# A change to a kernel

A Trainium2 kernel in Tile. Each change is traced through the code before it is run; then its result is given, and at the end why.

## The inputs

From the reference program:

~~~python
D_MODEL = 1024
BATCH = 1
SEQ = 1024
DEPTH = 1
CHUNK = 64
PLE_DIM = 256
N_MIXERS = 3
LN_EPS = 1e-5
DEEPNORM_ALPHA = (2 * DEPTH) ** 0.25
DEEPNORM_BETA = (8 * DEPTH) ** -0.25
A_HEADS = 4
A_DK = D_MODEL // 8
A_DV = D_MODEL // 4
A_CONV = 4
B_HEADS = 4
B_DK = D_MODEL // 8
B_DV = D_MODEL // 4
B_RANK = 16
B_TAU = 16.0
C_EXPAND = 128
C_HEADS = D_MODEL // C_EXPAND
C_DV = D_MODEL // C_HEADS
N_EXPERTS = 16
N_GROUPS = 4
EXPERTS_PER_GROUP = N_EXPERTS // N_GROUPS
TOP_K = 2
D_EXPERT = D_MODEL // 2
N_A = (DEPTH + N_MIXERS - 1) // N_MIXERS
N_B = (DEPTH + N_MIXERS - 2) // N_MIXERS
N_C = DEPTH // N_MIXERS
A_PROJ = 2 * A_HEADS * A_DK + 2 * A_HEADS * A_DV + 2 * A_HEADS
B_PROJ = 2 * B_HEADS * B_DK + 2 * B_HEADS * B_DV + B_RANK
C_PROJ = 2 * C_HEADS * C_EXPAND + 2 * C_HEADS * C_DV
kernel_name = 'hybrid_mlstm_gla_hgrn2_moe_trunk'
~~~

The reference program's inputs, by name, type and shape:

~~~text
x: float32 [1, 1024, 1024]
p: float32 [1, 1, 1024, 256]
ln1_g: float32 [1, 1024]
ln1_b: float32 [1, 1024]
ln2_g: float32 [1, 1024]
ln2_b: float32 [1, 1024]
mlstm_w_in: float32 [1, 1024, 3080]
mlstm_conv: float32 [1, 4, 1024]
mlstm_gate_b: float32 [1, 8]
mlstm_norm_g: float32 [1, 1024]
mlstm_w_out: float32 [1, 1024, 1024]
gla_w_in: float32 [0, 1024, 3088]
gla_w_a2: float32 [0, 16, 512]
gla_b_a: float32 [0, 512]
gla_norm_g: float32 [0, 1024]
gla_w_out: float32 [0, 1024, 1024]
hgrn_w_in: float32 [0, 1024, 4096]
hgrn_lb: float32 [1, 1024]
hgrn_norm_g: float32 [0, 1024]
hgrn_w_out: float32 [0, 1024, 1024]
router_w: float32 [1024, 16]
router_b: float32 [16]
exp_w_gate: float32 [1, 16, 1024, 512]
exp_w_up: float32 [1, 16, 1024, 512]
exp_w_down: float32 [1, 16, 512, 1024]
ple_w_proj: float32 [1, 256, 1024]
ple_w_gate: float32 [1, 1024, 1024]
~~~

## The kernel

This version passes the check below. Parts that the changes do not touch are left out, as marked.

~~~python
import math
from contextlib import ExitStack
from functools import partial
import numpy as np
import concourse.bacc as bacc
import concourse.bass as bass
import concourse.tile as tile
from concourse import mybir
from concourse.bass_utils import run_bass_kernel_spmd
F32 = mybir.dt.float32
F32R = mybir.dt.float32r
BF = mybir.dt.bfloat16
# ... lines 13 to 16 left out
PSUM = bass.MemoryType.PSUM
DRAM = bass.MemoryType.DRAM
T = 1024
D = 1024
NT = T // 128
ND = D // 128
H = 4
DK = 128
DV = 256
NE = 16
DE = 512
NF = DE // 128
PLE = 256
EPS = 1e-5
ALPHA = 2.0 ** 0.25
KSCALE = DK ** -0.5
BIG = 1.0e38
NMINI = 8
OVER = 128 * NE + 64 * NMINI
NOVER = 16
ORDER = [r for p in zip(range(NMINI), range(NMINI, NE)) for r in p] + list(range(NE - NMINI, NMINI))
POOL_SHARE = 4
POOL_PHASE = 0
EARLY = 6
RATE = 2
THM = 5
# ... lines 43 to 48 stand in the diff
EG = 'GG'
EU = 'VG'
NPP = 0
PR = 300
PR1 = 200
ZB = 4
IAT = 1
TH = 1
TV = 1
ADG = 1
ZG = (1, 2, 3, 4, 5, 6, 7)
HS, HV, HG = 1024, 1024, 1024
NB = dict(xg=2, xt=2, ht=2, yo=2, e=2)
def trunk(ctx, tc, io, out):
    nc = tc.nc
    V, S, G, PE, SP = nc.vector, nc.scalar, nc.gpsimd, nc.tensor, nc.sync
    def pool(name, bufs=1, **kw):
        return tc.tile_pool(name=name, bufs=bufs, **kw)
    def f32(ap):
# ... lines 68 to 70 left out
    def split(hi, lo, src, eng=None):
        n = src.shape[-1]
        part = lambda a, i, w: a[..., i:i + w] if w < n else a
        eng = eng or V
        wh = HS if n == 2048 else n
        wl = (HV if eng is V else HG) if n == 2048 else n
        for i in range(0, n, wh):
            CONV[0] = S.activation(part(hi, i, wh), part(src, i, wh), AF.Copy)
        for i in range(0, n, wl):
            ins = eng.tensor_tensor(part(lo, i, wl), part(src, i, wl), part(f32(hi), i, wl), op=ALU.subtract)
        return ins
    def product(ps, terms, start=True, stop=True):
        n = len(terms)
        for i, (a, b) in enumerate(terms):
            ins = PE.matmul(ps, a, b, start=start and i == 0, stop=stop and i == n - 1)
        MM.append(ins.ins)
    const = ctx.enter_context(pool("const"))
    dram = ctx.enter_context(tc.tile_pool(name="dram", bufs=1, space=DRAM))
# ... lines 89 to 125 left out
    def routing_constants(p):
        s192 = p.tile([128, 1056], F32, name="s192", tag="wr", bufs=3)[:, :192]
        tk0 = p.tile([128, 1056], F32, name="tk0", tag="wr", bufs=3)[:, :2 * NT].rearrange("p (c i) -> p c i", c=NT)
        S.dma_start(c16, io["c16"].to_broadcast([128, 3, NE]))
        S.dma_start(pcol, io["pcol"])
        S.dma_start(s192, io["s192"].to_broadcast([128, 192]))
        S.dma_start(tk0, io["tokid"])
        S.dma_start(rb, io["rb"].to_broadcast([128, NE]))
# ... lines 134 to 141 left out
    with ExitStack() as pa:
        xpool = pa.enter_context(pool("xT"))
        wpool = pa.enter_context(pool("wA"))
        pmm = pa.enter_context(pool("pmm", bufs=3, space=PSUM))
        pr = ExitStack()
        rp = pr.enter_context(pool("rec", bufs=2, side="right"))
        psm = pr.enter_context(pool("psm", bufs=2, space=PSUM, side="right"))
        pnu = pr.enter_context(pool("pnu", bufs=2, space=PSUM, side="right"))
        puu = pr.enter_context(pool("puu", bufs=1, space=PSUM, side="right"))
# ... lines 151 to 153 left out
        XH = [xpool.tile([128, ND, 512], F32R, name=f"xh{i}") for i in range(2)]
        XL = [xpool.tile([128, ND, 512], F32R, name=f"xl{i}") for i in range(2)]
        def load_x(half, k2):
            raw = rp.tile([128, T], F32, name="xr", tag="qk", bufs=4)
            SP.dma_start(raw, io["xt"][half, k2])
            for k in (2 * k2, 2 * k2 + 1):
                split(XH[half][:, k], XL[half][:, k], raw[:, 512 * (k % 2):512 * (k % 2) + 512])
        def load_w(src, n):
            raw = wpool.tile([128, 1056], F32, name="wr", tag="wr", bufs=3)[:, :n]
            SP.dma_start(raw, src)
            hi = wpool.tile([128, 1056], F32R, name="wh", tag="wh", bufs=4)[:, :n]
            lo = wpool.tile([128, 1056], F32R, name="wl", tag="wl", bufs=4)[:, :n]
            split(hi, lo, raw)
            return hi, lo
        QK = {}
        def qk_units(*us, first=False):
            w, z = {}, {}
            for u in us:
                w[u] = [p.rearrange("p (k c) -> p k c", k=ND) for p in load_w(io["wqk"][u], ND * 128)]
                z[u] = rp.tile([128, T + 3], F32, name="z")
                G.memset(z[u][:, 0:3], 0.0)
            for half in range(2):
                ps = {u: pmm.tile([128, 512], F32, name="mm") for u in us}
                for k in range(ND):
                    if first and k % 2 == 0:
                        load_x(half, k // 2)
                    for u in us:
                        wh, wl = w[u]
                        product(ps[u], [(wh[:, k], XH[half][:, k]), (wh[:, k], XL[half][:, k]),
                                        (wl[:, k], XH[half][:, k])], k == 0, k == ND - 1)
                for u in us:
                    S.activation(z[u][:, 3 + 512 * half:515 + 512 * half], ps[u], AF.Copy)
            for u in us:
# ... lines 187 to 196 left out
        def vo_product(ps, w, t):
            half, o = divmod(t, 4)
            for k in range(ND):
                wh, wl = w[k // 4]
                xh = XH[half][:, k, 128 * o:128 * o + 128]
                xl = XL[half][:, k, 128 * o:128 * o + 128]
                product(ps, [(xh, wh[:, k % 4]), (xh, wl[:, k % 4]), (xl, wh[:, k % 4])],
                        k == 0, k == ND - 1)
        VH, VL = {}, {}
        zg = rp.tile([128, NT, 2 * H], F32, name="zg", bufs=1)
        def v_unit(h):
            n = 264 if h == 0 else 256
            w = vo_weights(io["wv0"] if h == 0 else io["wv"][h - 1], n)
            for t in range(NT):
                ps = pmm.tile([128, 512], F32, name="mm")
                vo_product(ps[:, :n], w, t)
                vh = rp.tile([128, 258], F32R, name="vh", bufs=9)
                vl = rp.tile([128, 258], F32R, name="vl", bufs=9)
                split(vh[:, :256], vl[:, :256], ps[:, :256])
                G.tensor_copy(vh[:, 256:258], onec[:, 0:2])
                G.tensor_copy(vl[:, 256:258], onec[:, 1:3])
                if h == 0:
                    V.tensor_copy(zg[:, t], ps[:, 256:264])
                VH[h, t], VL[h, t] = vh, vl
        def o_weights(h):
            return vo_weights(io["wo"][h], 256)
        def o_unit(h, w):
            for t in range(NT):
                ps = pmm.tile([128, 512], F32, name="mm")
                vo_product(ps[:, :256], w, t)
                sg = wpool.tile([128, 256], F32, name="sg", bufs=2)
                S.activation(sg, ps[:, :256], AF.Sigmoid)
                SP.dma_start(sig_d[t, :, h], sg)
# ... lines 230 to 233 left out
        def gates():
            V.tensor_tensor(zg, zg, gbias[:, None, :].to_broadcast([128, NT, 2 * H]), op=ALU.add)
# ... lines 236 to 245 left out
            mm = rp.tile([H, 3, NT], F32, name="mrow", bufs=1)
# ... lines 247 to 249 left out
            for c in range(NT):
                PE.matmul(pt[:H, c:c + 1], lf[:, c], onec[:, 0:1], start=True, stop=True)
            V.tensor_copy(mm[:, 1], pt[:H, :NT])
            br = [pmm.tile([128, 512], F32, name="mm") for _ in range(2)]
            for c in range(NT):
                o = br[c // 4][:H, 128 * (c % 4):128 * (c % 4) + 128]
                PE.matmul(o, li[:, c], ident, start=True, stop=False)
                PE.matmul(o, nlf[:, c], tri, start=False, stop=True)
            for c in range(NT):
# ... lines 259 to 261 left out
                V.tensor_tensor(mx[:, c + 1:c + 2], M[:, c, 127:128], mm[:, 1, c:c + 1], op=ALU.add)
            V.tensor_copy(mm[:, 0], mx[:, :NT])
            V.tensor_copy(mm[:, 2], M[:, :, 127])
            SP.dma_start(row_d[0], M.rearrange("h c j -> h (c j)"))
            wi = rp.tile([128, NT, 128], F32, name="wi", tag="wt", bufs=2)[:H]
            V.tensor_tensor(wi, mm[:, 0, :, None].to_broadcast([H, NT, 128]), M, op=ALU.subtract)
            S.activation(wi, wi, AF.Exp)
            SP.dma_start(row_d[1], wi.rearrange("h c j -> h (c j)"))
            pb = psm.tile([128, 128], F32, name="sm")
            for h in range(H):
                PE.matmul(pb[:, 24 * h:24 * h + 24], sel[:, h], mm.rearrange("h a c -> h (a c)"),
# ... lines 273 to 275 left out
            PE.matmul(pa_[:, :NT * H], tri, lf.rearrange("p c h -> p (c h)"), start=True, stop=True)
# ... lines 277 to 279 left out
            for c in range(NT):
                PE.transpose(pm[:, H * c:H * c + H], M[:, c], ident[:H, :H])
# ... lines 282 to 289 left out
        def rec(h):
            mb = rp.tile([128, NT, 128], F32, name="mb", bufs=1)
            SP.dma_start(mb.rearrange("p c j -> p (c j)"), row_d[0, h][None, :].to_broadcast([128, T]))
            wb = rp.tile([128, NT, 128], F32, name="wb", tag="wb", bufs=2)
            SP.dma_start(wb.rearrange("p c j -> p (c j)"), row_d[1, h][None, :].to_broadcast([128, T]))
# ... lines 295 to 302 left out
            for c in range(NT):
                cs = slice(128 * c, 128 * c + 128)
                qh, ql, kh, kl = small("qh"), small("ql"), small("kh"), small("kl")
                split(qh, ql, q[:, cs])
                split(kh, kl, kk[:, cs], G)
                st = psm.tile([128, 128], F32, name="sm")
                product(st, [(kh, qh), (kh, ql), (kl, qh)])
                P = rp.tile([128, 128], F32, name="P")
                V.scalar_tensor_tensor(P, st, KSCALE, wt[:, c], op0=ALU.mult, op1=ALU.mult)
                ph, pl = small("ph"), small("pl")
                split(ph, pl, P)
                vh, vl = VH[h, c], VL[h, c]
                nu = pnu.tile([128, 258], F32, name="nu")
                if c:
                    qs = rp.tile([128, 128], F32, name="qs")
                    G.tensor_tensor(qs, q[:, cs], wb[:, c], op=ALU.mult)
                    sh, sl = small("sh"), small("sl")
                    split(sh, sl, qs, G)
                    product(nu, [(sh, CH), (sh, CL), (sl, CH)], True, False)
                product(nu, [(ph, vh), (ph, vl), (pl, vh)], c == 0, True)
                nb = rp.tile([128, 256], F32, name="nb", bufs=3)
                S.activation(nb, nu[:, :256], AF.Copy)
                SP.dma_start(num_d[c, :, h], nb)
# ... lines 326 to 377 left out
        wo = pw.enter_context(pool("wout", side="right", reuse_waits="tile"))
        yp = pw.enter_context(pool("yp", side="right", reuse_waits="tile"))
        ptr = ctx.enter_context(pool("ptr2", bufs=3, space=PSUM, side="right", reuse_waits="tile"))
        pix = ctx.enter_context(pool("pix2", bufs=1, space=PSUM, side="right", reuse_waits="tile"))
# ... lines 382 to 391 left out
        V.tensor_tensor(rd, rd, flo, op=ALU.max)
        V.reciprocal(rd, rd)
        V.tensor_tensor(tmp, rd, rd, op=ALU.mult)
        V.tensor_tensor(tmp, tmp, ssq, op=ALU.mult)
        S.activation(tmp, tmp, AF.Sqrt, bias=epsc, scale=1.0 / DV)
        V.reciprocal(tmp, tmp)
        V.tensor_tensor(hs, rd, tmp, op=ALU.mult)
        WH, WL = [], []
# ... lines 400 to 413 left out
        def transposed(p, hi, lo, tagbase):
            res = [p.tile([128, ND, 128], F32R, name=f"{tagbase}{i}") for i in range(2)]
            def steps():
                for half in range(2):
                    for i, src in enumerate((hi, lo)):
                        pt = ptr.tile([128, 4, 128], F32R, name="tr")
                        for k in range(4):
                            kk = 4 * half + k
                            PE.transpose(pt[:, k], src[:, 128 * kk:128 * kk + 128], identr)
                        S.activation(res[i][:, 4 * half:4 * half + 4], f32(pt), AF.Copy)
                        yield
            return res, steps()
        def mixed(t, p):
            nm = yp.tile([128, H, DV], F32, name="nm")
            sg = yp.tile([128, H, DV], F32, name="sgm")
            SP.dma_start(nm, num_d[t])
            SP.dma_start(sg, sig_d[t])
            for h in range(H):
                V.scalar_tensor_tensor(nm[:, h], nm[:, h], hs[:, h, t:t + 1], sg[:, h],
                                       op0=ALU.mult, op1=ALU.mult)
            yh = yp.tile([128, D], F32R, name="yh")
            yl = yp.tile([128, D], F32R, name="yl")
            split(yh, yl, nm.rearrange("p h e -> p (h e)"), G)
            return transposed(p, yh, yl, "yt")
        o_unit(3, w3)
        yt, chain = mixed(0, yp)
        for _ in chain:
            pass
    W3 = (io["eg"], io["eu"], io["ed"])
    rawp = ctx.enter_context(pool("wraw", bufs=4, reuse_waits="tile"))
    def new_raw():
        return rawp.tile([128, 2048], F32, name="wraw")
    pmm = ctx.enter_context(pool("pmm2", bufs=4, space=PSUM, reuse_waits="tile"))
    HOME = {}
    def mt(shape, dt, name, tag=None, **kw):
        return HOME[tag or name].tile(shape, dt, name=name, tag=tag or name, **{"bufs": 2, **kw})
    def home(p, names):
        HOME.update({n: p for n in names.split()})
    pieces = [0]
    PIECES = {}
    def new_piece(kind):
        p = PIECES[kind]
# ... lines 456 to 458 left out
    def split_piece(raw, shape, into, eng=None):
        hi, lo = new_piece(into) if isinstance(into, int) else into
        pieces[0] += 1
        split(hi, lo, raw, eng or (G if pieces[0] % 4 == 0 else V))
# ... lines 463 to 465 left out
    def queue_piece(raw, shape, kind):
        hi, lo = new_piece(kind)
        pieces[0] += 1
        eng = G if pieces[0] % 4 == 0 else V
        left = [2]
# ... lines 471 to 474 left out
        for i in range(2):
            QUEUE.append(partial(chunk, slice(1024 * i, 1024 * i + 1024)))
# ... lines 477 to 486 left out
    def load_part(fetch, m, eng=None):
        res = []
        for half in range(2):
            shape = (4, 512) if m < 2 else (2, D)
            if fetch is None:
                res.append(split_piece(RAW[m, half], shape, m, eng and eng[half]))
            else:
                raw = new_raw()
                fetch(raw, m, half)
                res.append(queue_piece(raw, shape, m))
        return res
    def find_tokens(e, parts, nt=NT, p=None, pi=None):
        pi = pi or pix.tile([128, 512], F32, name="pi")
        new = p.tile if p else mt
        idx = [new([128, 1], I32, name="idx", bufs=3) for _ in parts]
        idf = new([128, 2, 2], F32, name="idf", bufs=1)
        for j, (a, b) in enumerate(parts):
            for c in range(nt):
                PE.matmul(pi[:b - a, 2 * j:2 * j + 2], e[:, c, a:b], tokid[:, c], start=c == 0, stop=c == nt - 1)
# ... lines 506 to 509 left out
    def gather_x(idx, n, rows=T):
        xg = mt([128, D], F32, name="xg")
        GATH[0] = G.indirect_dma_start(out=xg[:n], out_offset=None, in_=x1_d[:rows],
                                       in_offset=bass.IndirectOffsetOnAxis(ap=idx[:n, :1], axis=0))
        return xg, n
    def cut(xg, n):
        xh = mt([128, D], F32R, name="xh", bufs=1)
        xl = mt([128, D], F32R, name="xl", bufs=1)
        LAST[0] = split(xh[:n], xl[:n], xg[:n])
        return xh, xl
    def tr_full(res, hi, lo, nk, name):
        both = nk == NF and mt([128, 2, nk, 128], F32R, name=name)
        for i, src in enumerate((hi, lo)):
            dst = both[:, i] if both else mt([128, nk, 128], F32R, name=f"{name}{i}")
            res.append(dst)
            for q in range(nk // 4):
                pt = ptr.tile([128, 4, 128], F32R, name="tr")
                for k in range(4):
                    kk = 4 * q + k
                    PE.transpose(pt[:, k], src[:, 128 * kk:128 * kk + 128], identr)
                with tc.high_priority(offset=200):
# ... lines 531 to 534 left out
                yield
    def tr_mini(res, hi, lo, nk, name):
        dst = mt([128, nk, 128], F32R, name=name, bufs=1)
        res.append(dst)
        for q in range(nk // 4):
            pt = ptr.tile([128, 4, 128], F32R, name="tr")
            for k in range(4):
                kk = 4 * q + k
                for i, src in enumerate((hi, lo)):
                    PE.transpose(pt[:, k, 64 * i:64 * i + 64], src[:64, 128 * kk:128 * kk + 128],
                                 identr[:64, :64])
            with tc.high_priority(offset=200):
                (S.activation(dst[:, 4 * q:4 * q + 4], f32(pt), AF.Copy) if q % 2 == 0 else
                 V.tensor_copy(dst[:, 4 * q:4 * q + 4], f32(pt)))
            yield
    def first_full(res, x, w):
        ps = pmm.tile([128, 512], F32, name="mm")
        res.append(ps)
        xh, xl = x
        for k in range(ND):
            wh, wl = use(w[k // 4])
            product(ps, [(xh[:, k], wh[:, k % 4]), (xh[:, k], wl[:, k % 4]),
                         (xl[:, k], wh[:, k % 4])], k == 0, k == ND - 1)
            yield
    def first_mini(res, x, w, name):
        ps = pmm.tile([128, 512], F32, name="mm")
        for k in range(ND):
            wh, wl = use(w[k // 4])
            product(ps, [(x[0][:, k], wh[:, k % 4]), (x[0][:, k], wl[:, k % 4])], k == 0, k == ND - 1)
            if k == ND - 1:
                dst = mt([64, DE], F32, name=name, bufs=1)
                fold(ps, dst)
                res.append(dst)
            yield
    def part(f, *a):
        res = []
        return res, f(res, *a)
    def run(chain, n=NT * NE, also=None, first=0, every=1):
        for i, _ in zip(range(n), chain):
            tick()
            if also and i >= first and (i - first) % every == 0:
                next(also, None)
        if also:
            for _ in also:
                pass
    def now(chain):
        for _ in chain:
            pass
    def fold(ps, dst):
        t = mt([64, 512], F32, name="fold", bufs=1)
        S.activation(t, ps[64:], AF.Copy)
        V.tensor_tensor(dst, ps[:64], t, op=ALU.add)
# ... lines 587 to 593 left out
    def halves(sg, n):
        hb = mt([128, 2, DE], F32R, name="hh", bufs=1)
        hh, hl = hb[:, 0], hb[:, 1]
        split(hh[:n], hl[:n], sg[:n])
        return hh, hl
    def full_out(h, w, dst):
        hh, hl = h
        yo = mt([128, D], F32, name="yo")
        for n in range(2):
            ps = pmm.tile([128, 512], F32, name="mm")
            ns = slice(512 * n, 512 * n + 512)
            for k in range(NF):
                wh, wl = use(w[k // 2])
                product(ps, [(hh[:, k], wh[:, k % 2, ns]), (hh[:, k], wl[:, k % 2, ns]),
                             (hl[:, k], wh[:, k % 2, ns])], k == 0, k == NF - 1)
                if k == NF - 1:
                    S.activation(yo[:, ns], ps, AF.Copy)
                    if n:
                        dst(yo)
                yield
    def mini_out(h, w, dst):
        yo = mt([128, D], F32, name="yo")
        for n in range(2):
            ps = pmm.tile([128, 512], F32, name="mm")
            ns = slice(512 * n, 512 * n + 512)
            for k in range(NF):
                wh, wl = use(w[k // 2])
                product(ps, [(h[0][:, k], wh[:, k % 2, ns]), (h[0][:, k], wl[:, k % 2, ns])],
                        k == 0, k == NF - 1)
                if k == NF - 1:
                    fold(ps, yo[:64, ns])
                    if n:
                        dst(yo)
                yield
    LAST, GATH = [None], [None]
    FETCH, IDX, X, XM, WG, WU, WD, EM = ({} for _ in range(8))
    mini = lambda i: ORDER[i] < NMINI
    def fetcher(r):
        if r == 0:
            FETCH[0] = lambda raw, m, half: SP.dma_start(raw, W3[m][0, half])
            return
        ev = SP.value_load(rid[0:1, ORDER[r]:ORDER[r] + 1], min_val=0, max_val=NE - 1)
        def fetch(raw, m, half):
            SP.dma_start(raw, W3[m][bass.ds(ev, 1), half].rearrange("o p f -> (o p) f"))
# ... lines 638 to 645 left out
    def locate(r):
        idx = find_tokens(EM[r], [(0, 128), (128, 192)] if mini(r) else [(0, 128)])
        X[r] = gather_x(idx[0], 128)
        if mini(r):
            XM[r] = gather_x(idx[1], 64)
    def cut_rows(r):
        X[r] = cut(*X[r])
    def cut_mini(r):
        XM[r] = cut(*XM[r])
    def turn(r):
        parts, X[r] = X[r], []
        return tr_full(X[r], *parts, ND, "xt")
    def turn_mini(r):
        parts, XM[r] = XM[r], []
        return tr_mini(XM[r], *parts, ND, "xm")
    def extra_piece(src, kind):
        raw = new_raw()
        SP.dma_start(raw, src)
        return queue_piece(raw, (2, D), kind)
    def embed(ts):
        for t in ts:
            if t % 2 == 0:
                pbuf = new_raw().rearrange("p (a d) -> p a d", a=2)
            PP.append(pbuf[:, t % 2])
            for n in range(2):
                ns = slice(512 * n, 512 * n + 512)
                ps = pmm.tile([128, 512], F32, name="mm")
                for k in range(2):
                    ts = slice(128 * t, 128 * t + 128)
                    product(ps, [(pxt[0][:, k, ts], pwt[0][:, k, ns]), (pxt[0][:, k, ts], pwt[1][:, k, ns]),
                                 (pxt[1][:, k, ts], pwt[0][:, k, ns])], k == 0, k == 1)
                S.activation(PP[t][:, ns], ps, AF.Copy)
    PP = []
    pm_, pe_ = ExitStack(), ExitStack()
    with ExitStack() as pb_:
        sp = pb_.enter_context(pool("outs", reuse_waits="tile"))
        op = pb_.enter_context(pool("outp", bufs=2, reuse_waits="tile"))
        RW = sp.tile([128, ND, 2, NE], F32R, name="RW", bufs=1)
        RZ = sp.tile([128, ND, 2, NE], F32R, name="RZ", bufs=1)
        st2 = sp.tile([32, NE], F32, name="st2", bufs=1)
        S.dma_start(st2, io["st2"])
        gr = sp.tile([128, 2, ND, NE], F32, name="gr", bufs=1)
        ones = sp.tile([128, 128], F32, name="ones", bufs=1)
        cs = sp.tile([128, 2, NE], F32, name="cs", bufs=1)
        V.memset(ones, 1.0)
        for i in range(2):
            V.tensor_tensor(gr[:, i], rr, lncol[:, i, :, None].to_broadcast([128, ND, NE]), op=ALU.mult)
        split(RW[:, :, 0], RW[:, :, 1], gr[:, 0])
        V.tensor_copy(RZ[:, :, 0], f32(RW[:, :, 0]))
        V.memset(f32(RZ[:, :, 1]), 0.0)
        V.tensor_reduce(cs, gr.rearrange("p a k e -> p a e k"), axis=AX.X, op=ALU.add)
        pc = pix.tile([128, 512], F32, name="pi")
# ... lines 698 to 732 stand in the diff
                S.activation(z, z, AF.Identity, bias=mv[:, 3:4], scale=mv[:, 2:3])
                G.tensor_tensor(z, z, g1, op=ALU.mult)
                G.tensor_tensor(z, z, b1, op=ALU.add)
            else:
                V.scalar_tensor_tensor(z, z, mv[:, 0:1], g1, op0=ALU.subtract, op1=ALU.mult)
                V.scalar_tensor_tensor(z, z, mv[:, 2:3], b1, op0=ALU.mult, op1=ALU.add)
            return SP.dma_start(x1_d[128 * t:128 * t + 128], z)
        def logits(t):
            xt, turn = transposed(op, *ZX[t][1], "xt")
            yield from turn
            pl = pix.tile([128, 512], F32, name="pi")
            for k in range(ND):
                product(pl[:32, :128], [(RW[:, k].rearrange("p a e -> p (a e)"), xt[0][:, k]),
                                        (RZ[:, k].rearrange("p a e -> p (a e)"), xt[1][:, k])],
                        k == 0, k == ND - 1)
            with tc.high_priority(offset=PRZ):
                lt = sp.tile([32, 128], F32, name="lt", bufs=2)
                V.tensor_copy(lt, pl[:32, :128])
            yield
            PE.matmul(pl[:, 256:256 + NE], lt, st2, start=True, stop=True)
            mv, shift = MV[t]
            with tc.high_priority(offset=PRZ):
                V.scalar_tensor_tensor(LG[:, t], pl[:, 256:256 + NE], mv[:, 2:3], shift, op0=ALU.mult, op1=ALU.add)
            yield
        def select(c0, c1):
            n = c1 - c0
            tt = V.tensor_tensor
            tmp_ = lambda *sh: sp.tile([128, *sh], F32, name=f"sel{len(tmps)}_{n}", bufs=1 if n > 1 else 2)
# ... lines 761 to 765 left out
            over = lambda a, k: a[:, :, None].to_broadcast([128, n, k])
# ... lines 767 to 769 left out
            V.tensor_reduce(bm, lg, axis=AX.X, op=ALU.max)
            tt(sc, lg, over(bm, NE), op=ALU.subtract)
            S.activation(sc, sc, AF.Exp)
            V.tensor_reduce(sm, sc, axis=AX.X, op=ALU.add)
            V.reciprocal(sm, sm)
            rbb = rb[:, None, :].to_broadcast([128, n, NE])
# ... lines 776 to 791 left out
            def first_max(o, a, k, inv=False):
                V.tensor_reduce(bm, a, axis=AX.X, op=ALU.max)
                r = io16r[:, None, :k].to_broadcast([128, n, k])
# ... lines 795 to 799 left out
                V.tensor_reduce(bm, o, axis=AX.X, op=ALU.max)
                if n == 1:
                    V.tensor_scalar(o, o, bm, -BIG if inv else None, op0=ALU.is_lt if inv else ALU.is_equal,
                                    **(dict(op1=ALU.mult) if inv else {}))
                else:
                    tt(o, o, over(bm, k), op=ALU.is_lt if inv else ALU.is_equal)
                    if inv:
                        V.tensor_scalar(o, o, -BIG, None, op0=ALU.mult)
            first_max(t2, t1, 4, True)
            tt(s4, s4, flat(t2)[:, :, None].to_broadcast([128, n * 4, 4]), op=ALU.add)
            first_max(OH[:, 0, c0:c1], sl, NE)
            V.scalar_tensor_tensor(sl, OH[:, 0, c0:c1], -3.0 * BIG, sl, op0=ALU.mult, op1=ALU.add)
            first_max(OH[:, 1, c0:c1], sl, NE)
            tt(AB[:, :, c0:c1].rearrange("p e c -> p c e"), OH[:, 0, c0:c1], OH[:, 1, c0:c1], op=ALU.add)
        def first_tokens():
            ab = AB[:, 0, :EARLY]
            inc = sp.tile([128, EARLY], BF, name="inc")
            e = yp.tile([128, EARLY, 128], BF, name="e0", tag="sgm")
            p = pmm.tile([128, 512], F32, name="mm")
            V.tensor_tensor_scan(inc, RS[:, 0, :EARLY], ab, 0.0, op0=ALU.mult, op1=ALU.add)
# ... lines 820 to 825 stand in the diff
            for c in range(EARLY):
                V.tensor_scalar(e[:, c], slots1[:, :128], v[:, c:c + 1], None, op0=ALU.is_equal)
            V.tensor_scalar(skip, p[:, 8:9], 128.0, 128.0, op0=ALU.min, op1=ALU.subtract)
            yield
            idx = find_tokens(e, [(0, 128)], EARLY, sp, p[:, 16:32])[0]
# ... lines 831 to 887 stand in the diff
        wp = [pe_.enter_context(pool(f"moew{i}", side="right", reuse_waits="tile")) for i in range(2)]
# ... lines 889 to 904 stand in the diff
        used = [0, 0]
        def carve(*shape):
            n = math.prod(shape)
            j = 0 if used[0] + n <= D else 1
            v = space[j][:, used[j]:used[j] + n]
            used[j] += n
            assert used[j] <= D
            if len(shape) > 1:
                names = "abc"[:len(shape)]
                v = v.rearrange(f"p ({' '.join(names)}) -> p {' '.join(names)}", **dict(zip(names, shape)))
            return v
        r1 = lambda: carve(NE)
        tt = V.tensor_tensor
        flat = lambda a: a.rearrange("p a b -> p (a b)")
        over_e = lambda a: a[:, None, :].to_broadcast([128, NT, NE])
        rows = lambda a: a[:, :, None].to_broadcast([128, NE, NE])
        cols = lambda a: a[:, None, :].to_broadcast([128, NE, NE])
        def fetch(r, m):
            return load_part(FETCH[r], m)
        def out_full(r, h):
            b0 = first_slot(r)
            return full_out(h, WD[r], lambda yo: SP.dma_start(y_d[b0:b0 + 128], yo))
        def out_mini(r, h):
# ... lines 928 to 935 stand in the diff
        pp = pmm.tile([128, 512], F32, name="mm")
        cntp, prefp = pp[:, NT * NE:NT * NE + NE], pp[:, :NT * NE]
        PE.matmul(prefp, trb[:, 0], flat(AB), start=True, stop=False)
        PE.matmul(prefp, trb[:, 1], flat(incl), start=False, stop=True)
        PE.matmul(cntp, trb[:, 1], incl[:, :, NT - 1], start=True, stop=True)
        prefs = carve(NE, NT)
        pref = prefs.rearrange("p e c -> p c e")
        cnt, key, rank, cap, base, ob, idr, exc, osl, dlt, zero16 = (r1() for _ in range(11))
        big = carve(NE, NE)
        big2 = carve(NE, NE)
        V.tensor_copy(flat(prefs), prefp)
        V.tensor_scalar(prefs[:, 0, EARLY:], prefs[:, 0, EARLY:], skip, None, op0=ALU.subtract)
        V.scalar_tensor_tensor(val0, prefs[:, 0], 192.0, AB[:, 0], op0=ALU.is_lt, op1=ALU.mult)
        V.scalar_tensor_tensor(val0, prefs[:, 0], 1.0, val0, op0=ALU.add, op1=ALU.mult)
        with tc.high_priority(offset=PRE):
            eb = mt([128, NT, 64], BF, name="eb", tag="ht")
            for c in range(NT):
                V.tensor_scalar(eb[:, c], slots1[:, 128:192], val0[:, c:c + 1], None, op0=ALU.is_equal)
            XM[0] = gather_x(find_tokens(eb, [(0, 64)])[0], 64)
        V.scalar_tensor_tensor(key, cntp, 16.0, keyb, op0=ALU.mult, op1=ALU.add)
# ... lines 956 to 958 left out
        V.tensor_reduce(rank, big, axis=AX.X, op=ALU.add)
        V.tensor_scalar(cap, rank, float(NMINI), 64.0, op0=ALU.is_lt, op1=ALU.mult)
        tt(big2, cols(rank), rows(io16), op=ALU.is_equal)
        V.tensor_scalar(cap, cap, 128.0, None, op0=ALU.add)
# ... lines 963 to 965 left out
        V.tensor_reduce(idr, big2, axis=AX.X, op=ALU.add)
        V.scalar_tensor_tensor(v1, pref, 1.0, fit, op0=ALU.add, op1=ALU.mult)
# ... lines 968 to 970 left out
        both = lambda a: a[:, None].to_broadcast([128, 2, NT, NE])
# ... lines 972 to 974 left out
        V.tensor_reduce(rk, qk, axis=AX.X, op=ALU.add)
        V.tensor_reduce(va, pk, axis=AX.X, op=ALU.add)
        vk = pk.rearrange("p k c e -> p k (c e)").rearrange("p k (e c) -> p k e c", c=NT)
        for k in range(2):
            tt(vk[:, k], rk[:, k, None, :].to_broadcast([128, NE, NT]),
               io16[:, :, None].to_broadcast([128, NE, NT]), op=ALU.is_equal)
        for k in range(2):
            tt(vk[:, k], vk[:, k], va[:, k, None, :].to_broadcast([128, NE, NT]), op=ALU.mult)
        tt(val, vk[:, 0], vk[:, 1], op=ALU.add)
        V.tensor_scalar(base, rank, float(NMINI), 64.0, op0=ALU.min, op1=ALU.mult)
        V.scalar_tensor_tensor(base, rank, 128.0, base, op0=ALU.mult, op1=ALU.add)
# ... lines 986 to 989 left out
        tt(ob8, exc[:, :, None].to_broadcast([128, NE, 8]), thr[:, None, :].to_broadcast([128, NE, 8]),
           op=ALU.is_gt)
        V.tensor_reduce(ob, ob8, axis=AX.X, op=ALU.add)
        V.memset(zero16, 0.0)
        V.tensor_tensor_scan(oend, ob, zero16, 0.0, op0=ALU.add, op1=ALU.add)
        tt(obase, oend, ob, op=ALU.subtract)
        V.tensor_copy(trips, oend[:, NE - 1:NE])
        V.scalar_tensor_tensor(osl, obase, 128.0, cap, op0=ALU.mult, op1=ALU.subtract)
        V.tensor_scalar(osl, osl, float(OVER), None, op0=ALU.add)
# ... lines 999 to 1005 left out
        V.tensor_reduce(slf, qk, axis=AX.X, op=ALU.add)
# ... lines 1007 to 1009 left out
        V.tensor_reduce(wtk, qk, axis=AX.X, op=ALU.add)
        wsum = carve(NT)
        tt(wsum, wtk[:, 0], wtk[:, 1], op=ALU.add)
        V.tensor_scalar(wsum, wsum, ALPHA, None, op0=ALU.mult)
        V.reciprocal(wsum, wsum)
        tt(wtk, wtk, wsum[:, None, :].to_broadcast([128, 2, NT]), op=ALU.mult)
# ... lines 1016 to 1019 left out
        E = mybir.EngineType
        manual.enter_context(tc.manual_schedule(engines=MAN(E)))
        sg = silu(g[0], 128)
        u, chain = part(first_full, X[0], WU[0])
        run(chain)
        hf = halves(gated(sg, u[0], 128), 128)
        cut_mini(0)
        chain = turn_mini(0)
        now(chain)
        gm, chain = part(first_mini, XM[0], WG[0], "gs")
        run(chain, 4)
        fetcher(1)
        fetcher(2)
        ht, tchain = part(tr_full, *hf, NF, "ht")
        now(tchain)
        run(chain)
        WG[1] = fetch(1, 0)
        chain = out_full(0, ht)
        run(chain, 2)
        locate(1)
        mark(2)
        run(chain)
        sg = silu(gm[0], 64)
        um, chain = part(first_mini, XM[0], WU[0], "us")
        run(chain, 4)
        cut_rows(1)
        run(chain)
        WU[1] = fetch(1, 1)
        sg = gated(sg, um[0], 64)
        now(turn(1))
        hm = halves(sg, 64)
# ... lines 1051 to 1053 left out
        g, chain = part(first_full, X[1], WG[1])
        run(chain, 5)
        hmt, c2 = part(tr_mini, *hm, NF, "hm")
        now(c2)
        run(chain)
        sg = silu(g[0], 128)
        WG[2] = fetch(2, 0)
        run(out_mini(0, hmt))
        WD[1] = fetch(1, 2)
        for r in range(1, NE):
            if r + 2 < NE:
                fetcher(r + 2)
            u, chain = part(first_full, X[r], WU[r])
            run(chain, 2)
# ... lines 1068 to 1071 left out
            if r == 1:
                run(chain, also=turn(2), first=2)
                cut_mini(2)
            elif r < last and mini(r + 1):
                run(chain, also=turn_mini(r + 1), first=2, every=2)
            else:
                run(chain)
            hf = halves(gated(sg, u[0], 128), 128)
            if mini(r):
                sg = silu(gm[0], 64)
                um, chain = part(first_mini, XM[r], WU[r], "us")
                run(chain)
                sg = gated(sg, um[0], 64)
            if r < last:
                WU[r + 1] = fetch(r + 1, 1)
            else:
                WU[NE] = [extra_piece(io["pgw"][i], 1) for i in range(2)]
            ht, tchain = part(tr_full, *hf, NF, "ht")
            if r < last:
                g, chain = part(first_full, X[r + 1], WG[r + 1])
                if mini(r):
                    run(chain, 4)
                    now(tchain)
                    hm = halves(sg, 64)
                    if r + 2 < NE:
                        cut_rows(r + 2)
                    run(chain)
                elif r == 1:
                    run(chain, also=turn_mini(2), first=4, every=2)
                else:
                    run(chain)
                if r + 2 < NE and not mini(r + 1):
                    WG[r + 2] = fetch(r + 2, 0)
            now(tchain)
            if r < last:
                sg = silu(g[0], 128)
            if r < last and mini(r + 1):
                gm, chain = part(first_mini, XM[r + 1], WG[r + 1], "gs")
                run(chain, 4)
                if r + 2 < NE:
                    cut_rows(r + 2)
                run(chain)
                if r + 2 < NE:
                    WG[r + 2] = fetch(r + 2, 0)
            if r + 1 == last:
                pwt = extra_piece(io["ppw"], 0)
                pxt = extra_piece(io["pt"], 0)
            if r == last:
                raws = [new_raw() for _ in range(2)]
                for i in range(2):
                    SP.dma_start(raws[i], io["pgw"][2 + i])
            chain = out_full(r, ht)
            tx = turn(r + 2) if r + 2 < NE else iter(())
            if mini(r):
                run(chain, THM, also=None)
                hmt, c2 = part(tr_mini, *hm, NF, "hm")
                now(c2)
                run(chain, also=tx)
                chain = out_mini(r, hmt)
                run(chain, 4)
                if r + 2 < NE and mini(r + 2):
                    cut_mini(r + 2)
                run(chain)
            else:
                run(chain, 4)
                run(chain, also=tx)
            if r < last:
# ... lines 1139 to 1141 left out
        manual.close()
        with tc.If(n_over > 0), tc.For_i(0, n_over):
# ... lines 1144 to 1149 left out
            V.tensor_reduce(ef[:, 0:1], ohb[:, 0], axis=AX.X, op=ALU.add)
# ... lines 1151 to 1155 left out
            own = [(new_piece(2), new_raw()) for _ in range(2)]
            W = {}
            def fetch(m):
                for half in range(2):
                    G.indirect_dma_start(out=own[half][1], out_offset=None,
                                         in_=W3[m].rearrange("e i p f -> (e i p) f"),
                                         in_offset=bass.IndirectOffsetOnAxis(ap=wi[:, half:half + 1], axis=0))
            def parts(m):
                for half in range(2):
                    W[half] = split_piece(own[half][1], (4, 512) if m < 2 else (2, D), own[half][0], V)
# ... lines 1166 to 1172 left out
            for k in range(2):
                V.tensor_tensor(e2[:, k], slots1[:, None, :128].to_broadcast([128, NT, 128]),
                                svb[:, k, :, None].to_broadcast([128, NT, 128]), op=ALU.is_equal)
            V.tensor_tensor(e2[:, 0], e2[:, 0], e2[:, 1], op=ALU.add)
            idx = find_tokens(e2[:, 0], [(0, 128)])[0]
            x, chain = part(tr_full, *cut(*gather_x(idx, 128)), ND, "xt")
            now(chain)
            gu = []
            for m in range(2):
                parts(m)
                fetch(m + 1)
                now(first_full(gu, x, W))
            hf = halves(gated(silu(gu[0], 128), gu[1], 128), 128)
            parts(2)
            ht, chain = part(tr_full, *hf, NF, "ht")
            now(chain)
            hh, hl = ht
            for k in range(NF):
                wh, wl = W[k // 2]
                for n in range(2):
                    ns = slice(512 * n, 512 * n + 512)
                    product(gu[n], [(hh[:, k], wh[:, k % 2, ns]), (hh[:, k], wl[:, k % 2, ns]),
                                    (hl[:, k], wh[:, k % 2, ns])], k == 0, k == NF - 1)
# ... lines 1196 to 1198 left out
            G.indirect_dma_start(out=y_d, out_offset=bass.IndirectOffsetOnAxis(ap=wi[:, 2:3], axis=0),
# ... lines 1200 to 1202 left out
        pm_.close()
        op = pe_.enter_context(pool("fin", bufs=2, reuse_waits="tile"))
        AD = G if ADG else V
        def sums2(t):
            ts = slice(128 * t, 128 * t + 128)
            y = [op.tile([128, D], F32, name=f"y{k}") for k in range(2)]
            for k in range(2):
                G.indirect_dma_start(out=y[k], out_offset=None, in_=y_d,
                                     in_offset=bass.IndirectOffsetOnAxis(ap=slot[:, k, t:t + 1], axis=0))
            z = mt([128, D], F32, name="z", tag=("yo", "xg")[t % 2])
            (G if t in ZG else SP).dma_start(z, x1_d[ts])
            if t == 0:
                for a, n in (g2, "ln2_g"), (b2, "ln2_b"):
                    G.dma_start(a, io[n].to_broadcast([128, D]))
            for k in range(2):
                V.scalar_tensor_tensor(z, y[k], wtk[:, k, t:t + 1], z, op0=ALU.mult, op1=ALU.add)
            bs = mt([128, 2, 6], F32, name="bs")
            for n in range(2):
                V.bn_stats(bs[:, n], z[:, 512 * n:512 * n + 512])
            mv = mt([128, 4], F32, name="mv", bufs=3)
# ... lines 1223 to 1227 left out
        def norm2(t, z, mv):
            V.scalar_tensor_tensor(z, z, mv[:, 0:1], g2, op0=ALU.subtract, op1=ALU.mult)
            xh = mt([128, D], F32R, name="xh", bufs=1)
            xl = mt([128, D], F32R, name="xl", bufs=1)
# ... lines 1232 to 1256 left out
        with tc.high_priority(offset=PR):
# ... lines 1258 to 1261 left out
        with tc.high_priority(offset=PR):
            x2t = turn2(*x2)
        with tc.high_priority(offset=PR1):
            Z[1] = sums2(1)
            x2 = norm2(1, *Z[1])
        for t in range(NT):
# ... lines 1268 to 1275 left out
            for n in range(2):
                ns = slice(512 * n, 512 * n + 512)
                ps = pmm.tile([128, 512], F32, name="mm")
# ... lines 1279 to 1338 left out
def _build(nc, shapes):
    io = {n: nc.dram_tensor(n, s, F32, kind="ExternalInput").ap() for n, s in shapes.items()}
# ... lines 1341 to 1349 left out
~~~

## The check

Each version is built for the chip and then run in the instruction-level simulator with its race detector on. The run must end, and the outputs must be finite and agree with the reference within bounds. A version can fail by a data race, a semaphore race, a deadlock, NaN or inf, wrong values, a read of memory that it has not written, or a refusal by the build. The simulator fills memory that was never written with NaN and refuses most reads of bytes that still belong to an earlier tile. Tile gives a tile its slot at its first write; tiles of one tag take their slots in the order in which the code first writes them, while other ready work may be reordered; a deadlock over slots is found when the kernel is built. The race detector takes semaphore waits and drains, with what follows from them, as order. Queue order serves between TensorE's matmuls and transposes, except in the row-tile case below; on another engine it does not order a compute instruction's write after an earlier compute instruction's read, whatever the distance. It also counts as data races, when nothing orders them, two engines on one PSUM bank and 32-partition quadrant, reads included; two matmuls from different row tiles of one tiling mode into one bank and quadrant; and two Pool instructions in which different Q7 cores both read or both write the same 16 partitions, the cores being counted from each operand's start partition. A wait on an engine's compute instruction covers its earlier compute instructions. Most reads of SBUF or PSUM bytes last written under another tensor's name are refused, padding included.

## Change 1, to the kernel above

~~~diff
--- before.py
+++ after.py
@@ -43,6 +43,7 @@
 MAN = lambda E: {E.Activation, E.DVE, E.Pool}
 PRE = 300
 YS = 1
+TM = 0
 F1 = 1
 PRS = 1000
 PRZ = 200
@@ -698,35 +699,45 @@
         PE.matmul(pc[:, :2 * NE], ones, cs.rearrange("p a e -> p (a e)"), start=True, stop=True)
         V.tensor_copy(cs.rearrange("p a e -> p (a e)"), pc[:, :2 * NE])
         MV = {}
+        g1 = op.tile([128, D], F32, name="g1", bufs=1)
+        b1 = op.tile([128, D], F32, name="b1", bufs=1)
         def project(t, yt):
             yth, ytl = yt
+            last = t == NT - 1
             z = op.tile([128, D], F32, name="zres")
             xr = op.tile([128, D], F32, name="xres")
             SP.dma_start(xr, io["x"][128 * t:128 * t + 128])
-            bs = sp.tile([128, 2, 6], F32, name="bs", bufs=2)
             xh = op.tile([128, D], F32R, name="xh2")
             xl = op.tile([128, D], F32R, name="xl2")
+            bs = sp.tile([128, 2, 6], F32, name="bs", bufs=2)
             ZX[t] = z, (xh, xl)
-            for n in range(2):
+            ps = [pmm.tile([128, 512], F32, name="mm") for _ in range(2)]
+            PZ[t] = ps, xr, bs
+            for n, k in [(n, k) for k in range(ND) for n in range(2)] if last else [(n, k) for n in range(2) for k in range(ND)]:
                 ns = slice(512 * n, 512 * n + 512)
-                ps = pmm.tile([128, 512], F32, name="mm")
-                for k in range(ND):
-                    product(ps, [(yth[:, k], WH[k][:, ns]), (yth[:, k], WL[k][:, ns]),
-                                 (ytl[:, k], WH[k][:, ns])], k == 0, k == ND - 1)
-                    if k == ND - 1:
-                        with tc.high_priority(offset=PRZ):
-                            V.scalar_tensor_tensor(z[:, ns], xr[:, ns], ALPHA, ps, op0=ALU.mult, op1=ALU.add)
-                            split(xh[:, ns], xl[:, ns], z[:, ns], V if n or t == NT - 1 else G)
-                            V.bn_stats(bs[:, n], z[:, ns])
-                    yield
+                product(ps[n], [(yth[:, k], WH[k][:, ns]), (yth[:, k], WL[k][:, ns]),
+                                (ytl[:, k], WH[k][:, ns])], k == 0, k == ND - 1)
+                yield
+        def normed(t, n):
+            ns = slice(512 * n, 512 * n + 512)
+            z, (xh, xl) = ZX[t]
+            ps, xr, bs = PZ[t]
+            V.scalar_tensor_tensor(z[:, ns], xr[:, ns], ALPHA, ps[n], op0=ALU.mult, op1=ALU.add)
+            yield
+            split(xh[:, ns], xl[:, ns], z[:, ns], V if n or t == NT - 1 else G)
+            V.bn_stats(bs[:, n], z[:, ns])
+            yield
+        def stats(t):
             mv = sp.tile([128, 4], F32, name="mv", bufs=3)
-            V.bn_aggr(mv[:, 0:2], bs)
+            V.bn_aggr(mv[:, 0:2], PZ[t][2])
             S.activation(mv[:, 2:3], mv[:, 1:2], AF.Sqrt, bias=epsc)
+            yield
             V.reciprocal(mv[:, 2:3], mv[:, 2:3])
             V.scalar_tensor_tensor(mv[:, 3:4], mv[:, 0:1], -1.0, mv[:, 2:3], op0=ALU.mult, op1=ALU.mult)
             shift = sp.tile([128, NE], F32, name="shift", bufs=3)
             V.scalar_tensor_tensor(shift, cs[:, 0], mv[:, 3:4], cs[:, 1], op0=ALU.mult, op1=ALU.add)
             MV[t] = mv, shift
+            yield
         def store1(t, z):
             mv = MV[t][0]
             if t == NT - 1:
@@ -820,6 +831,7 @@
             PE.matmul(p[:, :EARLY], trb[:, 0], ab, start=True, stop=False)
             PE.matmul(p[:, :EARLY], trb[:, 1], inc, start=False, stop=True)
             PE.matmul(p[:, 8:9], trb[:, 1], inc[:, EARLY - 1:EARLY], start=True, stop=True)
+            yield
             v = val0[:, :EARLY]
             V.scalar_tensor_tensor(v, p[:, :EARLY], 128.0, ab, op0=ALU.is_lt, op1=ALU.mult)
             V.scalar_tensor_tensor(v, p[:, :EARLY], 1.0, v, op0=ALU.add, op1=ALU.mult)
@@ -831,57 +843,74 @@
             xg = op.tile([128, D], F32, name="xg0", tag="xres")
             GATH[0] = G.indirect_dma_start(out=xg, out_offset=None, in_=x1_d[:128 * EARLY],
                                            in_offset=bass.IndirectOffsetOnAxis(ap=idx, axis=0))
+            yield
             xh = op.tile([128, D], F32R, name="xh0", tag="xh2")
             xl = op.tile([128, D], F32R, name="xl0", tag="xl2")
             split(xh, xl, xg)
             X[0] = xh, xl
             yield
-        ZX, RAW = {}, {}
+        ZX, PZ, RAW = {}, {}, {}
+        E = mybir.EngineType
         manual = ExitStack()
-        manual.enter_context(tc.manual_schedule(engines={mybir.EngineType.PE}))
-        for t in range(NT):
+        manual.enter_context(tc.manual_schedule(engines={E.PE, E.Activation, E.DVE, E.Pool} if TM == 0 else {E.PE}))
+        for t in range(NT - 1):
+            if t == TM and t:
+                manual.close()
+                manual.enter_context(tc.manual_schedule(engines={E.PE, E.Activation, E.DVE, E.Pool}))
             chain = project(t, yt)
+            if t:
+                st = stats(t - 1)
+                next(st)
+            yt, ychain = mixed(t + 1, op)
+            if t:
+                next(st)
+                store1(t - 1, ZX[t - 1][0])
+            else:
+                for a, n in (g1, "ln1_g"), (b1, "ln1_b"):
+                    S.dma_start(a, io[n].to_broadcast([128, D]))
+            if t == 4:
+                for m in range(2):
+                    for half in range(2):
+                        RAW[m, half] = new_raw()
+                        SP.dma_start(RAW[m, half], W3[m][0, half])
             run(chain, 2)
-            fchain = None
             if t:
                 lchain = logits(t - 1)
                 run(lchain, 2)
                 run(chain, 2)
                 run(lchain, 2)
-                if t == EARLY + 1:
-                    run(chain, F1)
-                    fchain = first_tokens()
-                    with tc.high_priority(offset=PRE):
-                        next(fchain)
-                    run(chain, 3 - F1)
-                else:
-                    run(chain, 3)
+                run(chain, 3)
                 run(lchain, 1)
-                run(chain, 2)
+                run(chain, 1)
+                now(normed(t, 0))
+                run(chain, 1)
                 run(lchain, 1)
-                with tc.high_priority(offset=PRS):
-                    if t == 4:
-                        select(0, t)
-                    elif t > 4:
-                        select(t - 1, t)
-                if fchain:
-                    with tc.high_priority(offset=PRE):
-                        next(fchain)
-                store1(t - 1, ZX[t - 1][0])
-            if t == 0:
-                g1 = op.tile([128, D], F32, name="g1", bufs=1)
-                b1 = op.tile([128, D], F32, name="b1", bufs=1)
-                S.dma_start(g1, io["ln1_g"].to_broadcast([128, D]))
-                S.dma_start(b1, io["ln1_b"].to_broadcast([128, D]))
-            if t + 1 < NT:
-                yt, ychain = mixed(t + 1, op)
-                run(chain, NT * NE, ychain, YS)
-            if t == 4:
-                for m in range(2):
-                    for half in range(2):
-                        RAW[m, half] = new_raw()
-                        SP.dma_start(RAW[m, half], W3[m][0, half])
-            run(chain)
+                if t >= 4:
+                    select(t - 1 if t > 4 else 0, t)
+            else:
+                run(chain, 6)
+                now(normed(t, 0))
+            run(chain, NT * NE, ychain, YS)
+            if t < NT - 2:
+                now(normed(t, 1))
+        t = NT - 1
+        chain = project(t, yt)
+        fchain = first_tokens()
+        run(chain, 2)
+        next(fchain)
+        nchain = normed(t - 1, 1)
+        next(nchain)
+        next(fchain)
+        now(nchain)
+        lchain = logits(t - 1)
+        run(chain, 2)
+        run(lchain, 2)
+        run(chain, 2)
+        next(fchain)
+        now(stats(t - 1))
+        run(lchain, 2)
+        store1(t - 1, ZX[t - 1][0])
+        run(chain)
         pw.close()
         home(pe_.enter_context(pool("moe", side="right", reuse_waits="tile")),
              "xh xl xt0 xt1 ht sg hh yo idx idf ohb ef wi svb bs mv")
@@ -889,16 +918,37 @@
         PIECES[0] = wp
         home(pe_.enter_context(pool("moex", side="right", reuse_waits="tile")), "xg")
         fetcher(0)
-        lchain = logits(NT - 1)
-        now(turn(0))
         WG[0] = load_part(None, 0, eng=[dict(V=V, G=G)[c] for c in EG])
-        now(lchain)
-        select(NT - 1, NT)
-        store1(NT - 1, ZX[NT - 1][0])
+        next(fchain)
+        xchain = turn(0)
+        run(xchain, 3)
+        run(lchain, 1)
+        now(xchain)
+        nchain = [normed(t, n) for n in range(2)]
+        for _ in range(2):
+            for c in nchain:
+                next(c)
+        st = stats(t)
+        next(st)
+        g, gchain = part(first_full, X[0], WG[0])
+        run(gchain, 1)
+        run(lchain, 1)
+        next(st)
+        lchain = logits(t)
+        run(gchain, 1)
+        run(lchain, 2)
+        run(gchain, 1)
+        run(lchain, 2)
+        run(gchain, 1)
+        run(lchain, 1)
+        run(gchain, 1)
+        run(lchain, 1)
+        store1(t, ZX[t][0])
+        select(t - 1, NT)
     with pe_:
+        home(pe_.enter_context(pool("moem", reuse_waits="tile")), "xm hm gs us fold e")
         wp = [pe_.enter_context(pool(f"moew{i}", reuse_waits="tile")) for i in range(2, 6)]
-        PIECES[1], PIECES[2] = wp[:2], wp[2:]
-        home(pm_.enter_context(pool("moem", reuse_waits="tile")), "xm hm gs us fold e")
+        PIECES[2], PIECES[1] = wp[:2], wp[2:][::-1]
         last = NE - 1
         first_slot = lambda i: 128 * ORDER[i] + 64 * min(ORDER[i], NMINI)
         space = [mt([128, D], F32, name="space", tag=f"xt{i}") for i in range(2)]
@@ -928,8 +978,7 @@
             b0 = first_slot(r) + 128
             return mini_out(h, WD[r], lambda yo: SP.dma_start(y_d[b0:b0 + 64], yo[:64]))
         WU[0] = load_part(None, 1, eng=[dict(V=V, G=G)[c] for c in EU])
-        g, chain = part(first_full, X[0], WG[0])
-        now(chain)
+        now(gchain)
         WD[0] = fetch(0, 2)
         incl = mt([128, 2 * D], BF, name="incl", tag="xg")[:, :NE * NT].rearrange("p (e c) -> p e c", e=NE)
         V.tensor_tensor_scan(flat(incl), flat(RS), flat(AB), 0.0, op0=ALU.mult, op1=ALU.add)
~~~

### Trace

1. The hunks, in order.
- `TM = 0` is added.
- `project` is divided into `project`, `normed` and `stats`. It touches tags `zres`, `xres`, `xh2`, `xl2`, `bs`, `mv`, `shift` and two `mm` PSUM tiles per token block. `g1` and `b1` are named earlier.
- `first_tokens` gains two yields, one after its prefix matmuls and one after its gather.
- The token loop runs to `NT - 1`, with four engines under `manual_schedule`. Block 7 gets a written-out tail.
- After `pw.close()`, `turn(0)`, `first_full` for rank 0, `logits(7)` and `select(6, 8)` are interleaved.
- `moem` moves from `pm_` to `pe_`, ahead of the left `moew` pools. `PIECES[1]` and `PIECES[2]` exchange pools.
- `now(gchain)` replaces the later start of `first_full`.

2. `project` and `normed`. Does any `normed` read an unfinished `ps`? For t=0, `run(chain, 2)` and `run(chain, 6)` make 8 steps, which is n=0 with k=0..7, so `ps[0]` has its stop. For t=3 the counts are 2+2+3+1 = 8 before `now(normed(t, 0))`, the same point. `ps[1]` finishes in `run(chain, NT * NE, ychain, YS)`, ahead of `normed(t, 1)`. For t=6, `normed(6, 1)` is put off to the tail, after the whole of project(6). For t=7, `run(chain)` drains project(7) before both `normed(7, n)`. This closes.

3. `stats` and `MV`. `stats(t - 1)` at t=1..6 reads `bs` of blocks 0..5. Its second half is written by `normed(t-1, 1)`, which runs under `if t < NT - 2`, for t up to 5. Block 6 gets its second half from `nchain` before `now(stats(t - 1))`. The two `next(st)` calls, or `now(stats(t - 1))` for block 6, reach `MV[t] = mv, shift` before each `store1`. `g1` and `b1` are loaded at t=0, before the first store at t=1. This closes.

4. `logits` yields 4+1+1 = 6 times. In the loop the takes are 2, 2, 1, 1, so `LG[:, t-1]` is written before `select`. The selects are (0,4), (4,5), (5,6), which fill `AB` columns 0..5, all that `first_tokens` needs with `EARLY = 6`. For block 6 the takes are 2+2, then 1 inside `turn(0)`, then 1 after `run(gchain, 1)`. For block 7 they are 2, 2, 1, 1. `select(t - 1, NT)` then covers 6 and 7. The single `pi` slot is held by block 6 until its `LG` operation at take 6, and block 7 first writes it at its own take 5, which is later. This closes.

5. Slots in the fixed order: can a write wait for a release issued later on the same engine? Tag `xres`, 2 slots: xr(7) takes the slot of xr(5). `xg0` needs that of xr(6), whose last read is the first half of `normed(6, 1)`. That half runs at `next(nchain)`, before the gather. Tag `xh2`: `xh0` takes the slot of xh(5). xh(7) needs that of xh(6), whose transposes end with `run(lchain, 2)` before `store1(6)`. Tag `mm`, 4 slots: at the tail ps(6)[1], ps(7)[0], ps(7)[1] and `p` make four. `g` is first written after the first three are consumed by `normed`. No cycle appears here.

6. The early gather reads `x1_d[:768]`. `store1(5)` is written in iteration 6, before the gather in program order, so Tile sees the DRAM dependency. The transposed operands `xh` and `xl` are separate from `z`, so `store1` normalising `z` in place before `logits` does no harm.

7. The pool move. The old line put `moem` in `pm_`, and the later code reads `pm_.close()` followed by `op = pe_.enter_context(pool("fin", bufs=2, reuse_waits="tile"))`. After the change, `moem` sits in `pe_`, which is held until `with pe_` ends. Does `fin` still fit? `pm_.close()` no longer frees `moem`. The sum per partition, in bytes, when `fin` is opened:
- `wraw`: 4 × 8192 = 32768.
- Pieces: each is hi and lo of 2048 four-byte elements, 16384. `load_part(None, 0, ...)` holds two pieces of kind 0, and `load_part(None, 1, ...)` two of kind 1. The overflow body holds two of kind 2 through `new_piece(2)`. That makes 6 × 16384 = 98304, one piece for each of the pools `moew0` to `moew5`, all in `pe_`. The body of `new_piece` is left out, but these simultaneous live tiles force the size.
- `moe`: `xh` and `xl` with bufs=1 take 8192; `xt0` and `xt1` at the default 2 take 16384; `ht` as `[128, 2, 4, 128]` × 2 takes 8192; `hh` takes 4096; `yo` × 2 takes 8192. The sum is 45056. `silu` is left out, so `sg` is counted as one 2048-byte tile only, giving 47104.
- `moex`: `xg` × 2 = 8192.
- Subtotal: 32768 + 98304 + 47104 + 8192 = 186368.

8. `moem`: `xm` is `[128, 8, 128]`, bufs=1, 4096. `hm` is 2048. `gs`, `us` and `fold` are `[64, 512]` F32, and a tile on 64 partitions reserves its bytes on all of them, so 3 × 2048 = 6144. That is 12288. `e` holds the one-hot for up to 192 slots over NT=8 in BF (as `parts` reaches 192), about 3072 each. `NB` says `e=2`, but its allocation is left out, so one copy gives 15360 at least.

9. `fin` holds `y0` and `y1`, `[128, D]` F32, bufs=2: 4 × 4096 = 16384 at least. The total is 186368 + 15360 + 16384 = 218112, before constants and small tiles. The Trainium skill's page on SBUF gives 224 KiB active less 16 KiB of descriptor scratch, about 208 KiB = 212992. The excess is 5120 bytes on the lowest count. With `sg` and `e` doubled it is 218112 + 2048 + 3072 = 223232, an excess of 10240.

10. That is close enough to the limit to test against the old layout. Before the change the MoE phase needed 186368 + 18432 = 204800 plus constants and small tiles, which leaves about 8,000 for them. The final phase exchanged 18432 of `moem` for 16384 of `fin`, so the old code fits. With both held the same model gives 221184 plus constants. Could some other pool be free by then? `outs` and `outp` are already excluded, `pw` is closed, and every item counted is in `pe_` or `ctx`, neither of which closes before `fin`. Sharing by side does not help either, since left and right draw on one partition. The suspicion stands.

11. Remaining places. `PIECES[1] = wp[2:][::-1]` only renames which pool each kind uses. `X[0]` is taken by `first_full` after `now(xchain)`, so both halves exist. `g` is finished by `now(gchain)` before `silu(g[0], 128)`. The `space` tiles take the second slots of `xt0` and `xt1`, since `X[0]` holds the first. Routing now also runs in code order on DVE, Activation and Pool. The lines that end this stretch are left out, and no backward wait shows in the printed part.

12. Weighing. The reordered loop, its tags and its PSUM use trace clean. The one fault is that `moem` outlives `pm_.close()`, so `fin` is opened on top of it and the SBUF sum passes the limit on every schedule. Allocation fails before anything is simulated. The forecast is a refusal by the build for lack of space, the uncertainty being the left-out tile sizes.

Verdict before the run: the build refuses it (chance of passing: 14 in 100).

### Result

The version was refused by the build.

~~~text
ValueError: Not enough space for pool "fin" with 16 kb per partition, max_allocated=0 in MemoryType.SB. There was 0 kb per partition left
  Pool allocated at kernel.py:1253
  line 1396, in kernel: _build(nc, {n: a.shape for n, a in arrays.items()})
  line 1391, in _build: with tile.TileContext(nc, schedule_with_timeline_sim=True) as tc, ExitStack() as ctx:
~~~

## Trying a fix

Steps 7 and 9 found this fault: "fin" is refused its 16 kb because `pm_.close()` no longer frees `moem`, leaving 0 kb. A repair must return `moem` to `pm_` and open it after the left `moew` pools, so that the early close can release it.

~~~diff
--- before.py
+++ after.py
@@ -947,7 +947,7 @@
         select(t - 1, NT)
     with pe_:
-        home(pe_.enter_context(pool("moem", reuse_waits="tile")), "xm hm gs us fold e")
         wp = [pe_.enter_context(pool(f"moew{i}", reuse_waits="tile")) for i in range(2, 6)]
         PIECES[2], PIECES[1] = wp[:2], wp[2:][::-1]
+        home(pm_.enter_context(pool("moem", reuse_waits="tile")), "xm hm gs us fold e")
         last = NE - 1
         first_slot = lambda i: 128 * ORDER[i] + 64 * min(ORDER[i], NMINI)
~~~

`pm_.close()` again frees `moem`, the newest left pool, before `fin` opens, and the passing version fitted with these same pool sizes. The exchange of `PIECES` stays. The `moew` pools now lie lower, over memory of `outs` and `outp`, but those pools' uses all come earlier in code order, so no backward wait is expected. The chief risk is a slot deadlock or race in the new four-engine order that the refusal hid, left-out lines included. Chance of passing: 77 in 100.

The patched version passed the check.

The run confirms that the patched version builds and passes the check; it was not run on a chip. The patch cures the fault for the check and gives up the new place of `moem` beneath the left `moew` pools. The cause's "must" is too strong: the code has `side="right"` pools, and entering `moem` in `pm_` after `moex` there is another candidate, untested. The exchanged `PIECES` were tested only together with the return of `moem` to `pm_`.

## Why change 1 failed

The deciding rule is the build's own refusal: a pool must fit beside every pool still open when it is allocated. The lifetimes come from the code. Before the change, `moem` was entered in `pm_` after the left `moew` pools, so `pm_.close()` gave its bytes back directly before `fin` was entered, and the two never had to fit together.

On a chip. The build refuses this version, so no program exists and nothing reaches a chip.

The trace in hindsight. Step 7 decided it, by following `moem` across the close of its old stack; steps 8 to 10 gave the sum. Steps 7 to 10 rested on left-out lines for `new_piece`, `sg` and the allocation of `e`, and step 10 could not total the constants. The refusal settles which pool fails and that no space remains then, but it does not confirm the byte totals. The token loop of steps 2 to 6 was not run on the failing version, since the refusal came first. The patched version leaves that loop as the change wrote it and passes, so no deadlock or race was hidden there that the check finds.

To carry over. When a pool is moved to another `ExitStack`, find the close of the old stack and, at each pool entered after it while the moved pool is still open, sum the bytes of every open pool.
